# Attention phase: interleaving the ScalarE evacuations of transposed attention with the two exponentials of a score pair

A Trainium2 kernel in raw Bass, reviewed for correctness before it was run.

## The reference

~~~python
import math
import jax, jax.numpy as jnp
from jax import lax
import numpy as np
D_MODEL = 1024
BATCH = 1
SEQ = 2048
DEPTH = 1
PL_DIM = 256
MIX_WIDTH = D_MODEL
DIFF_WIDTH = MIX_WIDTH // 2
RWKV_WIDTH = MIX_WIDTH - DIFF_WIDTH
DIFF_HEAD_DIM = 64
DIFF_HEADS = DIFF_WIDTH // (2 * DIFF_HEAD_DIM)
RWKV_HEAD = 64
RWKV_HEADS = RWKV_WIDTH // RWKV_HEAD
D_DECAY_LORA = 64
D_AAA_LORA = 64
D_GATE_LORA = 160
IN_COLS = 3 * DIFF_WIDTH + 3 * RWKV_WIDTH
ROPE_THETA = 10000.0
Q_BLOCK = 128
NORM_EPS = 1e-6
SUBLN_EPS = 1e-5
GN_EPS = 64e-5
N_GROUPS = 4
EXPERTS_PER_GROUP = 8
N_EXPERTS = N_GROUPS * EXPERTS_PER_GROUP
TOP_K = 2
D_EXPERT = 512
MOE_BLOCK = 128
MAX_POS_OFFSET = 1024
kernel_name = "hymba_diffattn_rwkv7_hmoe_block"
def rms_norm(x, g, eps=NORM_EPS):
    xf = x.astype(jnp.float32)
    y = xf * lax.rsqrt(jnp.mean(xf * xf, axis=-1, keepdims=True) + eps)
    return (y * g.astype(jnp.float32)).astype(x.dtype)
def token_shift(z):
    return jnp.pad(z, ((0, 0), (1, 0), (0, 0)))[:, :-1]
def rope_tables(positions):
    half = DIFF_HEAD_DIM // 2
    inv_freq = ROPE_THETA ** (-jnp.arange(half, dtype=jnp.float32) / half)
    ang = positions.astype(jnp.float32)[..., None] * inv_freq
    return jnp.cos(ang), jnp.sin(ang)
def apply_rope(t, cos, sin):
    c = cos[:, :, None, None, :]
    s = sin[:, :, None, None, :]
    t1, t2 = jnp.split(t.astype(jnp.float32), 2, axis=-1)
    return jnp.concatenate([t1 * c - t2 * s, t2 * c + t1 * s], axis=-1).astype(t.dtype)
def diff_attention(q, k, v, lam, out_g, lam_init):
    B, S = q.shape[0], q.shape[1]
    scale = DIFF_HEAD_DIM ** -0.5
    outs = []
    for start in range(0, S, Q_BLOCK):
        end = start + Q_BLOCK
        qb = q[:, start:end]
        kb = k[:, :end]
        vb = v[:, :end]
        s = jnp.einsum('bqhmd,bkhmd->bhmqk', qb, kb,
                       preferred_element_type=jnp.float32) * scale
        causal = jnp.arange(start, end)[:, None] >= jnp.arange(end)[None, :]
        s = jnp.where(causal, s, -jnp.inf)
        prob = jax.nn.softmax(s, axis=-1)
        attn = prob[:, :, 0] - lam * prob[:, :, 1]
        outs.append(jnp.einsum('bhqk,bkhe->bqhe', attn.astype(v.dtype), vb))
    o = jnp.concatenate(outs, axis=1)
    o = rms_norm(o, out_g, SUBLN_EPS) * (1.0 - lam_init)
    return o.reshape(B, S, DIFF_WIDTH)
def rwkv7_scan(r, w, k, v, a, b):
    B, S, H, N = r.shape
    def step(state, inp):
        r_t, w_t, k_t, v_t, a_t, b_t = inp
        sa = jnp.einsum('bhvk,bhk->bhv', state, a_t)
        state = (state * w_t[:, :, None, :] + sa[..., None] * b_t[:, :, None, :]
                 + v_t[..., None] * k_t[:, :, None, :])
        y = jnp.einsum('bhvk,bhk->bhv', state, r_t)
        return state, y
    xs = tuple(jnp.moveaxis(t, 1, 0) for t in (r, w, k, v, a, b))
    s0 = jnp.zeros((B, H, N, N), jnp.float32)
    _, y = lax.scan(step, s0, xs)
    return jnp.moveaxis(y, 0, 1)
def rwkv7_time_mix(h, zr, zk, zv, mu_rkv, mu_wag, w0, w1, w2, a0, a1, a2,
                   g1, g2, k_k, k_a, r_k, gn_w, gn_b):
    B, S, _ = h.shape
    H, N = RWKV_HEADS, RWKV_HEAD
    f32 = jnp.float32
    r = zr + (token_shift(zr) - zr) * mu_rkv[0]
    k = zk + (token_shift(zk) - zk) * mu_rkv[1]
    v = zv + (token_shift(zv) - zv) * mu_rkv[2]
    dh = token_shift(h) - h
    xw = h + dh * mu_wag[0]
    xa = h + dh * mu_wag[1]
    xg = h + dh * mu_wag[2]
    w_log = -jax.nn.softplus(-(w0 + jnp.tanh(xw @ w1) @ w2).astype(f32)) - 0.5
    decay = jnp.exp(-jnp.exp(w_log))
    a = jax.nn.sigmoid((a0 + (xa @ a1) @ a2).astype(f32))
    g = (jax.nn.sigmoid(xg @ g1) @ g2).astype(f32)
    def heads(t):
        return t.reshape(B, S, H, N).astype(f32)
    r, k, v, decay, a = heads(r), heads(k), heads(v), heads(decay), heads(a)
    kk = k * k_k.reshape(H, N).astype(f32)
    kk = kk * lax.rsqrt(jnp.maximum(jnp.sum(kk * kk, axis=-1, keepdims=True), 1e-24))
    k = k * (1.0 + (a - 1.0) * k_a.reshape(H, N).astype(f32))
    y = rwkv7_scan(r, decay, k, v, -kk, kk * a)
    mu = jnp.mean(y, axis=-1, keepdims=True)
    var = jnp.mean(jnp.square(y - mu), axis=-1, keepdims=True)
    y = ((y - mu) * lax.rsqrt(var + GN_EPS)).reshape(B, S, H * N)
    y = y * gn_w.astype(f32) + gn_b.astype(f32)
    bonus = jnp.sum(r * k * r_k.astype(f32), axis=-1, keepdims=True) * v
    y = y + bonus.reshape(B, S, H * N)
    return (y * g).astype(h.dtype)
def hier_moe(h, w_group, w_expert_router, w_gate, w_up, w_down):
    B, S, D = h.shape
    T = B * S
    xt = h.reshape(T, D)
    g_logits = (xt @ w_group).astype(jnp.float32)
    g_prob = jax.nn.softmax(g_logits, axis=-1)
    g_sel = jnp.argmax(g_logits, axis=-1)
    g_w = jnp.take_along_axis(g_prob, g_sel[:, None], axis=1)[:, 0]
    e_logits_all = jnp.einsum('td,gde->tge', xt, w_expert_router).astype(jnp.float32)
    e_logits = jnp.take_along_axis(e_logits_all, g_sel[:, None, None], axis=1)[:, 0]
    top_v, top_i = lax.top_k(e_logits, TOP_K)
    e_w = jax.nn.softmax(top_v, axis=-1) * g_w[:, None]
    expert_id = g_sel[:, None].astype(jnp.int32) * EXPERTS_PER_GROUP + top_i.astype(jnp.int32)
    A = T * TOP_K
    flat_e = expert_id.reshape(A)
    flat_tok = jnp.repeat(jnp.arange(T, dtype=jnp.int32), TOP_K)
    flat_w = e_w.reshape(A)
    order = jnp.argsort(flat_e)
    se = flat_e[order]
    counts = jnp.bincount(flat_e, length=N_EXPERTS)
    starts = jnp.cumsum(counts) - counts
    pcounts = (counts + MOE_BLOCK - 1) // MOE_BLOCK * MOE_BLOCK
    pends = jnp.cumsum(pcounts)
    pstarts = pends - pcounts
    dest = pstarts[se] + (jnp.arange(A) - starts[se])
    n_blocks = -(-A // MOE_BLOCK) + N_EXPERTS
    P = n_blocks * MOE_BLOCK
    buf_tok = jnp.full((P,), T, jnp.int32).at[dest].set(flat_tok[order])
    buf_w = jnp.zeros((P,), jnp.float32).at[dest].set(flat_w[order])
    block_e = jnp.minimum(
        jnp.searchsorted(pends, jnp.arange(n_blocks) * MOE_BLOCK, side='right'),
        N_EXPERTS - 1).astype(jnp.int32)
    x_pad = jnp.concatenate([xt, jnp.zeros((1, D), xt.dtype)], axis=0)
    xb = x_pad[buf_tok].reshape(n_blocks, MOE_BLOCK, D)
    def expert_block(args):
        xblk, e = args
        return (jax.nn.silu(xblk @ w_gate[e]) * (xblk @ w_up[e])) @ w_down[e]
    yb = lax.map(expert_block, (xb, block_e)).reshape(P, D)
    yb = yb.astype(jnp.float32) * buf_w[:, None]
    y = jax.ops.segment_sum(yb, buf_tok, num_segments=T + 1)[:T]
    return y.astype(h.dtype).reshape(B, S, D)
def setup_inputs(seed: int = 0) -> dict:
    key = jax.random.key(seed)
    ks = iter(jax.random.split(key, 48))
    L, D = DEPTH, D_MODEL
    def nrm(shape, scale):
        return jax.random.normal(next(ks), shape, jnp.float32) * scale
    def gain(shape):
        return 1.0 + nrm(shape, 0.02)
    def unif(shape):
        return jax.random.uniform(next(ks), shape, jnp.float32)
    x = nrm((BATCH, SEQ, D), 1.0)
    p = nrm((DEPTH, BATCH, SEQ, PL_DIM), 1.0)
    positions = (jnp.arange(SEQ, dtype=jnp.int32)[None, :]
                 + jax.random.randint(next(ks), (BATCH, 1), 0, MAX_POS_OFFSET, dtype=jnp.int32))
    return {
        "x": x,
        "p": p,
        "positions": positions,
        "attn_norm_g": gain((L, D)),
        "w_in": nrm((L, D, IN_COLS), D ** -0.5),
        "q_norm_g": gain((L, DIFF_HEAD_DIM)),
        "k_norm_g": gain((L, DIFF_HEAD_DIM)),
        "lambda_q1": nrm((L, DIFF_HEAD_DIM), 0.1),
        "lambda_k1": nrm((L, DIFF_HEAD_DIM), 0.1),
        "lambda_q2": nrm((L, DIFF_HEAD_DIM), 0.1),
        "lambda_k2": nrm((L, DIFF_HEAD_DIM), 0.1),
        "diff_out_g": gain((L, 2 * DIFF_HEAD_DIM)),
        "mu_rkv": unif((L, 3, RWKV_WIDTH)),
        "mu_wag": unif((L, 3, D)),
        "w0": jnp.linspace(-6.0, -1.0, RWKV_WIDTH, dtype=jnp.float32)[None, :] + nrm((L, RWKV_WIDTH), 0.1),
        "w_lora_a": nrm((L, D, D_DECAY_LORA), D ** -0.5),
        "w_lora_b": nrm((L, D_DECAY_LORA, RWKV_WIDTH), 0.1 * D_DECAY_LORA ** -0.5),
        "a0": nrm((L, RWKV_WIDTH), 0.1),
        "a_lora_a": nrm((L, D, D_AAA_LORA), D ** -0.5),
        "a_lora_b": nrm((L, D_AAA_LORA, RWKV_WIDTH), 0.5 * D_AAA_LORA ** -0.5),
        "g_lora_a": nrm((L, D, D_GATE_LORA), D ** -0.5),
        "g_lora_b": nrm((L, D_GATE_LORA, RWKV_WIDTH), D_GATE_LORA ** -0.5),
        "k_k": 0.85 + nrm((L, RWKV_WIDTH), 0.02),
        "k_a": 1.0 + nrm((L, RWKV_WIDTH), 0.02),
        "r_k": nrm((L, RWKV_HEADS, RWKV_HEAD), 0.1),
        "gn_w": gain((L, RWKV_WIDTH)),
        "gn_b": nrm((L, RWKV_WIDTH), 0.02),
        "w_out": nrm((L, MIX_WIDTH, D), MIX_WIDTH ** -0.5),
        "moe_norm_g": gain((L, D)),
        "w_group": nrm((L, D, N_GROUPS), D ** -0.5),
        "w_expert_router": nrm((L, N_GROUPS, D, EXPERTS_PER_GROUP), D ** -0.5),
        "w_gate": nrm((L, N_EXPERTS, D, D_EXPERT), D ** -0.5),
        "w_up": nrm((L, N_EXPERTS, D, D_EXPERT), D ** -0.5),
        "w_down": nrm((L, N_EXPERTS, D_EXPERT, D), D_EXPERT ** -0.5),
        "w_pl": nrm((L, PL_DIM, D), PL_DIM ** -0.5),
        "pl_norm_g": gain((L, D)),
        "pl_gate_norm_g": gain((L, D)),
        "w_pl_gate": nrm((L, D, D), D ** -0.5),
    }
def reference(x, p, positions, attn_norm_g, w_in, q_norm_g, k_norm_g, lambda_q1, lambda_k1,
              lambda_q2, lambda_k2, diff_out_g, mu_rkv, mu_wag, w0, w_lora_a, w_lora_b, a0,
              a_lora_a, a_lora_b, g_lora_a, g_lora_b, k_k, k_a, r_k, gn_w, gn_b, w_out,
              moe_norm_g, w_group, w_expert_router, w_gate, w_up, w_down, w_pl, pl_norm_g,
              pl_gate_norm_g, w_pl_gate):
    B, S, _ = x.shape
    cos, sin = rope_tables(positions)
    split_at = [DIFF_WIDTH, 2 * DIFF_WIDTH, 3 * DIFF_WIDTH,
                3 * DIFF_WIDTH + RWKV_WIDTH, 3 * DIFF_WIDTH + 2 * RWKV_WIDTH]
    for i in range(DEPTH):
        lam_init = 0.8 - 0.6 * math.exp(-0.3 * i)
        hn = rms_norm(x, attn_norm_g[i])
        z = hn @ w_in[i]
        dq, dk, dv, zr, zk, zv = jnp.split(z, split_at, axis=-1)
        q = apply_rope(rms_norm(dq.reshape(B, S, DIFF_HEADS, 2, DIFF_HEAD_DIM), q_norm_g[i]), cos, sin)
        k = apply_rope(rms_norm(dk.reshape(B, S, DIFF_HEADS, 2, DIFF_HEAD_DIM), k_norm_g[i]), cos, sin)
        v = dv.reshape(B, S, DIFF_HEADS, 2 * DIFF_HEAD_DIM)
        lam = (jnp.exp(jnp.sum(lambda_q1[i].astype(jnp.float32) * lambda_k1[i].astype(jnp.float32)))
               - jnp.exp(jnp.sum(lambda_q2[i].astype(jnp.float32) * lambda_k2[i].astype(jnp.float32)))
               + lam_init)
        o_diff = diff_attention(q, k, v, lam, diff_out_g[i], lam_init)
        o_rwkv = rwkv7_time_mix(hn, zr, zk, zv, mu_rkv[i], mu_wag[i], w0[i], w_lora_a[i],
                                w_lora_b[i], a0[i], a_lora_a[i], a_lora_b[i], g_lora_a[i],
                                g_lora_b[i], k_k[i], k_a[i], r_k[i], gn_w[i], gn_b[i])
        x = x + jnp.concatenate([o_diff, o_rwkv], axis=-1) @ w_out[i]
        x = x + hier_moe(rms_norm(x, moe_norm_g[i]), w_group[i], w_expert_router[i],
                         w_gate[i], w_up[i], w_down[i])
        gate = jax.nn.sigmoid(rms_norm(x, pl_gate_norm_g[i]) @ w_pl_gate[i])
        x = x + rms_norm(p[i] @ w_pl[i], pl_norm_g[i]) * gate
    return x
_drawn_inputs = setup_inputs
def setup_inputs(seed=0):
    import zlib
    import numpy as np
    out = dict(_drawn_inputs(seed))
    spreads = {}
    factors = {'q_norm_g': 2.943,
     'k_norm_g': 2.819,
     'lambda_q2': 4.537,
     'lambda_k2': 8.0,
     'diff_out_g': 9.477,
     'w_lora_a': 7.415,
     'w_lora_b': 7.273,
     'k_k': 23.039,
     'k_a': 4.166,
     'gn_w': 14.055,
     'gn_b': 16.136,
     'pl_norm_g': 24.354,
     'pl_gate_norm_g': 22.543,
     'lambda_q1': 8.0,
     'lambda_k1': 8.0,
     'moe_norm_g': 4.365}
    for name, (base, spread) in spreads.items():
        noise = np.random.default_rng([zlib.crc32(name.encode()), seed]).standard_normal(out[name].shape)
        drawn = base * np.exp(spread * noise) if base else spread * noise
        out[name] = __import__('jax').numpy.asarray(drawn.astype(out[name].dtype))
    for name, factor in factors.items():
        out[name] = (out[name] * factor).astype(out[name].dtype)
    return out
~~~

## The kernel before

This version passed the check below.

Parts that the change does not touch are left out, as marked.

~~~python
import math
from contextlib import ExitStack, nullcontext
import numpy as np
import concourse.bass as bass
from concourse import mybir
F32 = mybir.dt.float32
I32 = mybir.dt.int32
BF16 = mybir.dt.bfloat16
U32 = mybir.dt.uint32
ALU = mybir.AluOpType
ACT = mybir.ActivationFunctionType
AX = mybir.AxisListType
P = 128
SEQ, D = 2048, 1024
TILES = SEQ // P
KD = D // P
QKV = 1536
RW = 512
NORM_EPS = 1e-6
R_W, R_A, R_G = 64, 64, 160
R_ALL = R_W + R_A + R_G
DH = 64
ROPE_THETA = 10000.0
ROUND = 1.5 * 2.0 ** 23
TWO_PI = (6.28125, 1.9350051879882812e-03, 3.019916050561733e-07)
BANK = 512
# ... lines 27 to 34 left out
def phase_project(nc, t, ident):
    with ExitStack() as ctx:
        sb = lambda n, s, d=F32: ctx.enter_context(nc.sbuf_tensor(n, s, d))
        sems = []
        def sem(name):
            sems.append(t["semctx"].enter_context(nc.semaphore(name)))
# ... lines 41 to 75 left out
        ps = lambda n, s: ctx.enter_context(nc.psum_tensor(n, s, F32))
# ... lines 77 to 95 left out
        def _(sp):
# ... lines 97 to 115 left out
            def tile(i, j, s, last, load):
# ... lines 117 to 119 left out
                for c in range(2, 9):
                    if c == 2:
                        dst = t["v"][bass.ds(i * P, P), :]
                    elif c < 6:
                        dst = t["zr"][bass.ds(i * P + 1, P), (c - 3) * BANK:(c - 2) * BANK]
                    else:
                        dst = t["lo"][c - 6, bass.ds(i * P, P), :]
                    sp.wait_ge(staged[c], i + 1)
# ... lines 128 to 221 left out
        def _(dve):
# ... lines 223 to 235 left out
            dve.drain()
            nc.vector.tensor_scalar(ang, ang, math.pi, -math.pi, ALU.min, ALU.max).then_inc(s_ang, 1)
            dve.drain()
            nc.vector.scalar_tensor_tensor(turns, ang, -1.0, ang, ALU.mult, ALU.max).then_inc(s_ang, 1)
            dve.wait_ge(s_wl, 6 * 16)
            for k in range(KD):
# ... lines 242 to 261 left out
            def tile(i, j, s, last):
                if not last:
                    make_hn(i + 1, j + s, 1 - s)
                def evac(c):
# ... lines 266 to 268 left out
                    if c < 6:
                        nc.vector.tensor_copy(stage[c], pZ[:, c % 3, :]).then_inc(ev[c], 1)
                        if c >= 2:
                            dve.wait_ge(ev[c], i + 1)
                            dve.sem_inc(staged[c], 1)
                    else:
                        nc.vector.tensor_tensor(stage[c], pZ[:, c % 3, :], bias[:, c - 6, :], ALU.add).then_inc(ev[c], 1)
                evac(1)
# ... lines 277 to 308 left out
        def _(pe):
# ... lines 310 to 319 left out
            def tile(i, j, s, last_tile):
# ... lines 321 to 328 left out
                def free_bank(c):
                    if c < 3:
                        pe.wait_ge(ev[c + 6], i)
                    else:
                        pe.wait_ge(ev[c - 3], i + 1)
                def chunk(c):
# ... lines 335 to 369 left out
def phase_constants(nc, t, ident):
    with ExitStack() as ctx:
        s_id = t["semctx"].enter_context(nc.semaphore("C_ident"))
        s_z = t["semctx"].enter_context(nc.semaphore("C_zero_row"))
        zero = ctx.enter_context(nc.sbuf_tensor("zero_row", [1, QKV], F32))
# ... lines 375 to 386 left out
HEADS = 4
SUBLN_EPS = 1e-5
LAM_INIT = 0.8 - 0.6 * math.exp(0.0)
MASKED = -1e30
WIDE = BANK + BANK // 2
def phase_attention(nc, t, ident, spent=()):
    G = HEADS * TILES
    HEAD = [g // TILES for g in range(G)]
    ROW = [g % TILES if HEAD[g] % 2 == 0 else TILES - 1 - g % TILES for g in range(G)]
    KEYS = [(i + 1) * P for i in ROW]
    CH = [-(-w // WIDE) for w in KEYS]
    EDGE = [[(c * (KEYS[g] // P) // CH[g]) * P for c in range(CH[g] + 1)] for g in range(G)]
    W = [[EDGE[g][c + 1] - EDGE[g][c] for c in range(CH[g])] for g in range(G)]
    PAIRS = [(g, c) for g in range(G) for c in range(CH[g])]
    PAIR0 = [sum(CH[:g]) for g in range(G + 1)]
    N = len(PAIRS)
    UN = [-(-w // BANK) for w in KEYS]
    U = [[min(BANK, KEYS[g] - u * BANK) for u in range(UN[g])] for g in range(G)]
    UNIT0 = [sum(UN[:g]) for g in range(G + 1)]
    MULTI = [sum(n > 1 for n in CH[:g]) for g in range(G + 1)]
    def combined_beside(n):
        if n == N:
            return [(G - 1, u) for u in range(UN[G - 1])]
        g, c = PAIRS[n]
        if g == 0:
            return []
        a, b = -(-c * UN[g - 1] // CH[g]), -(-(c + 1) * UN[g - 1] // CH[g])
        return [(g - 1, u) for u in range(a, b)]
    with ExitStack() as ctx:
        sb = lambda n, s, d=F32: ctx.enter_context(nc.sbuf_tensor(n, s, d))
        sem = lambda n: t["semctx"].enter_context(nc.semaphore(n))
        ps = lambda n, s: ctx.enter_context(nc.psum_tensor(n, s, F32))
        kT = sb("kT_all", [P, HEADS, TILES, P]); qT = sb("qT_all", [P, HEADS, TILES, P])
        v = sb("v_all", [P, HEADS, TILES, P])
        prob = [[sb(f"prob{s}{m}", [P, TILES * P]) for m in range(2)] for s in range(2)]
        aT = [sb(f"attnT{s}", [P, BANK]) for s in range(2)]
        o_n = [sb(f"o_over_den{s}", [P, P]) for s in range(4)]; o_st = [sb(f"o_stage{s}", [P, P]) for s in range(2)]
        sq_junk = sb("o_sq", [P, 2, P])
        mask = sb("causal_mask", [P, P]); mask_h = sb("causal_mask_half", [P, P], BF16); ident_h = sb("ident_half", [P, P], BF16)
        nmax = [sb(f"neg_max{s}", [P, 3, 2]) for s in range(2)]
        sums = [sb(f"prob_sums{s}", [P, 3, 2]) for s in range(2)]
        fac = [sb(f"chunk_factor{s}", [P, 2, 2]) for s in range(2)]; part_sum = sb("scaled_sums", [P, 2, 2])
        den = sb("denominator", [P, 2]); rden = [sb(f"inv_denominator{s}", [P, 2]) for s in range(4)]
        kap = sb("map_ratio", [P, 3])
        oss = sb("o_sumsq", [P, 4]); ors = sb("o_rstd", [P, 1]); oms = sb("o_ms", [P, 1])
        pw = sb("o_consts", [P, 3])
        lamn = sb("neg_lam", [P, 1])
        lp = sb("lam_params", [P, 4, DH]); lprod = sb("lam_prod", [P, 2, DH]); lsum = sb("lam_sum", [P, 2]); lexp = sb("lam_exp", [P, 2])
        og = sb("o_gain", [P, P])
        pS = [ps(f"p_scores{s}", [P, 3 * BANK]) for s in range(2)]; pT = ps("p_attnT", [P, BANK]); pO = ps("p_o", [P, P])
        k_in = [sem(f"B_k{n}") for n in range(HEADS + 3)]; v_in = [sem(f"B_v{n}") for n in range(HEADS + 3)]; par_in = sem("B_par")
        consts = sem("B_consts"); half = sem("B_half"); gained = sem("B_gain"); lam_s = sem("B_lam_sum"); lam_e = sem("B_lam_exp")
        s_done = sem("B_scores"); tail_done = sem("B_scores_tail"); max_done = sem("B_max"); exp_done = sem("B_exp")
        fac_done = sem("B_factor"); resc_done = sem("B_rescaled")
        attn_done = sem("B_attn"); T_done = sem("B_attnT_psum"); Tc_done = sem("B_attnT")
        pv_done = sem("B_pv"); on_done = sem("B_o_over_den"); oss_done = sem("B_oss"); o_done = sem("B_o")
        o_out = [sem(f"B_out{s}") for s in range(2)]
        block = ctx.enter_context(nc.Block())
        def part(h, row):
            return row // 4 if h == 0 else h + 3
        def scores_of(n, w):
            step = BANK if w <= BANK else WIDE
            return pS[n % 2][:, 0:2 * step].rearrange("p (m k) -> p m k", m=2)[:, :, 0:w]
        @block.sync
        def _(sp):
            def rows_of(name, h, a, b):
                return t[name][a * P:b * P, h * P:(h + 1) * P].rearrange("(t p) n -> p t n", p=P)
            def load(h, a, b):
                n = part(h, a)
                sp.dma_start(kT[:, h, a:b, :], rows_of("kT", h, a, b)).then_inc(k_in[n], 16)
                sp.dma_start(qT[:, h, a:b, :], rows_of("qT", h, a, b)).then_inc(k_in[n], 16)
                sp.dma_start(v[:, h, a:b, :], rows_of("v", h, a, b)).then_inc(v_in[n], 16)
            load(0, 0, 4)
            for k, name in enumerate(("lambda_q1", "lambda_k1", "lambda_q2", "lambda_k2")):
                sp.dma_start(lp[:, k, :], t[name].partition_broadcast(P)).then_inc(par_in, 16)
            sp.dma_start(og[:], t["diff_out_g"].partition_broadcast(P)).then_inc(par_in, 16)
            for a in range(4, TILES, 4):
                load(0, a, a + 4)
            for h in range(1, HEADS):
                load(h, 0, TILES)
            for g in range(G):
                sp.wait_ge(o_done, g + 1)
                sp.dma_start(t["mix"][ROW[g] * P:(ROW[g] + 1) * P, HEAD[g] * P:(HEAD[g] + 1) * P], o_st[g % 2][:]).then_inc(o_out[g % 2], 16)
            for s in spent:
                sp.sem_clear(s)
            for s in range(2):
                sp.wait_ge(o_out[s], 16 * (G // 2))
        @block.gpsimd
        def _(pool):
            for n, c in enumerate((1.0 / P, SUBLN_EPS, -0.5)):
                pool.memset(pw[:, n:n + 1], c)
            pool.memset(mask[:], 0.0)
            pool.drain()
            pool.affine_select(out=mask[:], in_=mask[:], compare_op=ALU.is_ge, fill=MASKED, base=0,
                               pattern=[[-1, P]], channel_multiplier=1).then_inc(consts, 1)
            pool.drain()
            pool.wait_ge(gained, 1)
            for g in range(G):
                o = o_n[g % 4]
                pool.wait_ge(oss_done, g + 1)
                pool.tensor_scalar(oms[:], oss[:, g % 4:g % 4 + 1], pw[:, 0:1], pw[:, 1:2], ALU.mult, ALU.add)
                pool.drain()
                pool.tensor_tensor(ors[:], oms[:], pw[:, 2:3], ALU.pow)
                if g >= 2:
                    pool.wait_ge(o_out[g % 2], (g // 2) * 16)
                pool.tensor_tensor(o_st[g % 2][:], o[:], og[:], ALU.mult)
                pool.drain()
                pool.tensor_scalar(o_st[g % 2][:], o_st[g % 2][:], ors[:], None, ALU.mult).then_inc(o_done, 1)
        @block.scalar
        def _(act):
            act.wait_ge(lam_s, 1)
            nc.scalar.activation(lexp[:], lsum[:], ACT.Exp).then_inc(lam_e, 1)
            def exp(n, m):
                g, c = PAIRS[n]
                act.wait_ge(max_done, n + 1)
                nc.scalar.activation(prob[g % 2][m][:, EDGE[g][c]:EDGE[g][c + 1]], scores_of(n, W[g][c])[:, m, :], ACT.Exp,
                                     bias=nmax[g % 2][:, c, m:m + 1], accum_out=sums[g % 2][:, c, m:m + 1]).then_inc(exp_done, 1)
            def rescale(g):
                c = CH[g] - 1
                for m in range(2):
                    nc.scalar.activation(fac[g % 2][:, 0:c, m], nmax[g % 2][:, 0:c, m], ACT.Exp,
                                         bias=nmax[g % 2][:, c, m:m + 1], scale=-1.0).then_inc(fac_done, 1)
                act.wait_ge(exp_done, 2 * PAIR0[g + 1])
                act.wait_ge(fac_done, 2 * MULTI[g] + 2)
                for j in range(c):
                    p0 = prob[g % 2][0][:, EDGE[g][j]:EDGE[g][j + 1]]
                    last = nc.scalar.activation(p0, p0, ACT.Copy, scale=fac[g % 2][:, j, 0:1])
                last.then_inc(resc_done, 1)
            def copy_aT(g, u):
                n = UNIT0[g] + u
                act.wait_ge(T_done, n + 1)
                if n >= 2:
                    act.wait_ge(pv_done, n - 1)
                nc.scalar.copy(aT[n % 2][:, 0:U[g][u]], pT[:, 0:U[g][u]]).then_inc(Tc_done, 1)
            def take_o(g):
                act.wait_ge(pv_done, UNIT0[g + 1])
                if g >= 4:
                    act.wait_ge(o_done, g - 3)
                nc.scalar.activation(o_n[g % 4][:], pO[:], ACT.Copy, scale=rden[g % 4][:, 0:1]).then_inc(on_done, 1)
            def turned(n):
                for h, u in combined_beside(n):
                    copy_aT(h, u)
                    if u == 0 and h >= 1:
                        take_o(h - 1)
            for n in range(N):
                if n >= 1:
                    turned(n - 1)
                exp(n, 0)
                exp(n, 1)
                g, c = PAIRS[n]
                if c >= 1 and c == CH[g] - 1:
                    rescale(g)
            turned(N - 1)
            turned(N)
            take_o(G - 1)
        @block.vector
        def _(dve):
            dve.wait_ge(par_in, 16 * 5)
            dve.wait_ge(consts, 1)
            nc.vector.tensor_copy(mask_h[:], mask[:])
            nc.vector.tensor_copy(ident_h[:], ident[:]).then_inc(half, 1)
            nc.vector.tensor_tensor(lprod[:, 0, :], lp[:, 0, :], lp[:, 1, :], ALU.mult)
            nc.vector.tensor_tensor(lprod[:, 1, :], lp[:, 2, :], lp[:, 3, :], ALU.mult)
            nc.vector.tensor_scalar(og[:], og[:], 1.0 - LAM_INIT, None, ALU.mult).then_inc(gained, 1)
            dve.drain()
            nc.vector.tensor_reduce(lsum[:], lprod[:], AX.X, ALU.add).then_inc(lam_s, 1)
            dve.wait_ge(lam_e, 1)
            nc.vector.tensor_tensor(lamn[:], lexp[:, 1:2], lexp[:, 0:1], ALU.subtract)
            dve.drain()
            nc.vector.tensor_scalar(lamn[:], lamn[:], -LAM_INIT, None, ALU.add)
            dve.drain()
            def maxima(n):
                g, c = PAIRS[n]
                now = nmax[g % 2][:, c, :]
                dve.wait_ge(s_done, n + 1)
                if c == 0:
                    nc.vector.tensor_reduce(now, scores_of(n, W[g][c]), AX.X, ALU.max, negate=True).then_inc(max_done, 1)
                else:
                    nc.vector.tensor_reduce(now, scores_of(n, W[g][c]), AX.X, ALU.max, negate=True)
                    dve.drain()
                    nc.vector.tensor_tensor(now, now, nmax[g % 2][:, c - 1, :], ALU.min).then_inc(max_done, 1)
            def ratios(g):
                c, r = CH[g] - 1, rden[g % 4]
                dve.wait_ge(exp_done, 2 * PAIR0[g + 1])
                d = sums[g % 2][:, c, :]
                if c:
                    dve.wait_ge(fac_done, 2 * MULTI[g] + 2)
                    nc.vector.tensor_tensor(part_sum[:, 0:c, :], fac[g % 2][:, 0:c, :], sums[g % 2][:, 0:c, :], ALU.mult)
                    for j in range(c):
                        dve.drain()
                        nc.vector.tensor_tensor(den[:], d, part_sum[:, j, :], ALU.add)
                        d = den[:]
                    dve.drain()
                nc.vector.reciprocal(r[:], d)
                dve.drain()
                nc.vector.scalar_tensor_tensor(kap[:, c:c + 1], d[:, 0:1], r[:, 1:2], lamn[:], ALU.mult, ALU.mult)
                dve.drain()
                if c:
                    nc.vector.tensor_scalar(kap[:, 0:c], fac[g % 2][:, 0:c, 1], kap[:, c:c + 1], None, ALU.mult)
                    dve.drain()
                    dve.wait_ge(resc_done, MULTI[g] + 1)
            def combine(g, u):
                a, b = u * BANK, u * BANK + U[g][u]
                for j in range(CH[g]):
                    lo, hi = max(a, EDGE[g][j]), min(b, EDGE[g][j + 1])
                    if lo < hi:
                        p0, p1 = prob[g % 2][0][:, lo:hi], prob[g % 2][1][:, lo:hi]
                        last = nc.vector.scalar_tensor_tensor(p0, p1, kap[:, j:j + 1], p0, ALU.mult, ALU.add)
                last.then_inc(attn_done, 1)
            def square_sum(g):
                o = o_n[g % 4][:]
                dve.wait_ge(on_done, g + 1)
                nc.vector.tensor_tensor_reduce(sq_junk[:, g % 2, :], o, o, 1.0, 0.0, ALU.mult, ALU.add, oss[:, g % 4:g % 4 + 1]).then_inc(oss_done, 1)
            for n in range(N + 1):
                if n < N:
                    maxima(n)
                for g, u in combined_beside(n):
                    if u == 0:
                        ratios(g)
                    combine(g, u)
                if n >= 1:
                    for g, u in combined_beside(n - 1):
                        if u == 0 and g >= 1:
                            square_sum(g - 1)
            for g in (G - 2, G - 1):
                dve.drain()
                square_sum(g)
        @block.tensor
        def _(pe):
            pe.wait_ge(half, 1)
            def scores(n):
                g, c = PAIRS[n]
                h, w, out = HEAD[g], W[g][c], scores_of(n, W[g][c])
                diag = c == CH[g] - 1
                pe.wait_ge(k_in[part(h, ROW[g])], 32)
                if n >= 2:
                    pe.wait_ge(exp_done, 2 * n - 2)
                def product(m, a, b, stop):
                    r = slice(DH * m, DH * m + DH)
                    k0 = (EDGE[g][c] + a) // P
                    return nc.tensor.matmul(out[:, m, a:b], qT[r, h, ROW[g], :], kT[r, h, k0:k0 + (b - a) // P, :], start=True, stop=stop)
                def add(m, what):
                    return nc.tensor.matmul(out[:, m, w - P:w], ident_h[:], what[:], start=False, stop=True)
                if w <= BANK:
                    for m in range(2):
                        last = product(m, 0, w, not diag)
                    if diag:
                        for m in range(2):
                            last = add(m, mask_h)
                else:
                    mid = WIDE - BANK
                    tail = product(0, BANK, w, not diag)
                    if diag:
                        tail = add(0, mask_h)
                    tail.then_inc(tail_done, 1)
                    product(1, mid, w, not diag)
                    product(0, 0, BANK, True)
                    pe.wait_ge(tail_done, sum(W[x][y] > BANK for x, y in PAIRS[:n]) + 1)
                    last = product(1, 0, mid, True)
                    if diag:
                        last = add(1, mask_h)
                last.then_inc(s_done, 1)
            def turn(g, u):
                n = UNIT0[g] + u
                pe.wait_ge(attn_done, n + 1)
                if n >= 1:
                    pe.wait_ge(Tc_done, n)
                for b in range(U[g][u] // P):
                    last = nc.tensor.transpose(pT[:, b * P:(b + 1) * P], prob[g % 2][0][:, u * BANK + b * P:u * BANK + (b + 1) * P], ident[:])
# ... lines 656 to 670 left out
            for n in range(N + 1):
                if n + 1 < N:
                    scores(n + 1)
                for unit in combined_beside(n):
                    turn(*unit)
                    if before:
# ... lines 677 to 679 left out
HV = 8
CK = 64
DECAY = math.exp(-0.5)
GN_EPS = 64e-5
LEVELS = (1, 2, 4, 8, 16, 32)
class Events:
    def __init__(self, sem, names):
        self.sem, self.at = sem, {n: k + 1 for k, n in enumerate(names)}
        assert len(self.at) == len(names)
        self.n, self.seen = len(names), 0
    def value(self, name, step):
        return self.nth(self.at[name], step)
# ... lines 692 to 696 left out
AB = "ab"
PE_JOBS = (["cum", "G3a", "G3b", "G1a", "G1b", "Tr0a", "Tr0b", "Wa", "X1a", "X1b", "Wb", "TX1a", "TX1b", "G2a", "G2b",
# ... lines 699 to 701 left out
PREP_JOBS = ("cum", "pc", "T0", "T1", "T2", "T3")
TAIL = ("Wa", "Wb", "MN0", "MN1", "RT0", "RT1", "Y0", "S0", "S1", "Ya", "Yb", "sqy", "s1", "yc", "s2", "yn", "ysum", "rsy", "out")
PREP = PREP_JOBS + ("P", "cumsb", "Pex", "sqk", "vcopy", "kp", "ssk", "kkn", "Ah", "Bh", "bon", "T_init", "rkv", "kk0", "rsk", "ex", "b", "Kh", "Rh", "rk", "bv")
ACT_EV = ["P", "cumsb", "Tr0a", "Tr0b", "Wa", "X1a", "X1b", "Wb", "sqk", "Tr1a", "Tr1b", "Pex", "X2a", "X2b", "Y0", "Tr2a", "Tr2b",
          "X3a", "X3b", "Tr3a", "Tr3b", "D", "sqy", "pc", "X4a", "X4b", "vcopy", "Tr4a", "T0", "Tr4b", "T1", "X5a", "T2", "X5b", "T3", "Tr5"]
DVE_EV = ["G3a", "G3b", "G1a", "G1b", "TX1a", "TX1b", "G2a", "G2b", "kp", "ssk", "MN0", "MN1", "kkn", "RT0", "RT1", "TX2a", "TX2b", "S0",
          "S1", "TX3a", "TX3b", "Ya", "Yb", "s1", "yc", "Ah", "Bh", "s2", "TX4a", "TX4b", "bon", "yn", "TX5"]
POOL_EV = ["rkv", "kk0", "rsk", "ex", "b", "Kh", "Rh", "rk", "T_init", "rsy", "bv", "out"]
MAIN_JOBS = [n for n in PE_JOBS if n not in PREP_JOBS]
BANKS = 6
CHUNKS = (slice(0, CK), slice(CK, 2 * CK))
def phase_rwkv(nc, t, ident):
    with ExitStack() as ctx:
        sb = lambda n, s, d=F32: ctx.enter_context(nc.sbuf_tensor(n, s, d))
        sem = lambda n: t["semctx"].enter_context(nc.semaphore(n))
        two = lambda n, s, d=F32: [sb(f"{n}{k}", s, d) for k in range(2)]
        assert len(MAIN_JOBS) % BANKS == 0
        z = two("c_z", [P, 3 * RW]); rkv = two("c_rkv", [P, 3 * RW])
        sig = two("c_sig", [P, RW]); a = two("c_a", [P, RW]); g = two("c_g", [P, RW])
# ... lines 721 to 725 left out
        AD = two("c_AD", [P, 2, HV, DH])
# ... lines 727 to 730 left out
        T = two("c_T", [P, HV, CK])
        TT = two("c_TT", [P, HV, CK]); X = sb("c_X", [P, HV, CK])
        WU = sb("c_WU", [P, HV, 2, DH]); RpT = sb("c_RpT", [P, 4, P]); Y0 = sb("c_Y0", [P, RW])
        MT = sb("c_MT", [P, 2, 4, DH]); NN = sb("c_NN", [P, 2, 4, DH]); St = sb("c_Stmp", [P, 4, DH])
        S = [two(f"c_S{k}", [P, 4, DH]) for k in range(2)]
        y = sb("c_y", [P, RW]); s1 = sb("c_s1", [P, HV]); s2 = sb("c_s2", [P, HV]); rsy = sb("c_rsy", [P, HV]); yo = sb("c_yo", [P, RW])
        cst = sb("c_consts", [P, 4, HV]); tiny = sb("c_tiny", [P, HV])
        maskG = sb("c_maskG", [P, 2, P]); maskC = sb("c_maskC", [P, 2, CK]); i64 = sb("c_i64", [P, CK]); ind = sb("c_ind", [P, 2])
        lv = sb("c_levels", [P, len(LEVELS), CK], I32); bits = sb("c_bits", [P, 3, CK], I32)
        ps = ctx.enter_context(nc.psum_tensor("p_ring", [P, 8, BANK], F32))
        z_in = [sem(f"C_z_in{k}") for k in range(2)]; g_in = [sem(f"C_g_in{k}") for k in range(2)]; par = sem("C_params"); o_out = sem("C_out")
        cs_p = sem("C_masks"); passed = sem("C_passed")
        PE = Events(sem("C_pe"), PE_JOBS); AC = Events(sem("C_act"), ACT_EV)
        DV = Events(sem("C_dve"), DVE_EV); PO = Events(sem("C_pool"), POOL_EV)
        block = ctx.enter_context(nc.Block())
        def bank(name):
            return ps[:, MAIN_JOBS.index(name) % BANKS, :] if name in MAIN_JOBS else ps[:, BANKS + PREP_JOBS.index(name) % 2, :]
        def owner(name):
            ev = {"cum": "cumsb"}.get(name, name)
            return (AC, ev) if ev in AC.at else (DV, ev)
        def steps(eng, body):
            body(-1, 1, {"prep"}, None)
# ... lines 753 to 758 left out
        def nth(tile, j, ahead):
            return tile // 2 if isinstance(tile, int) else j + ahead
        def group(name):
            return "tail" if name in TAIL else "prep" if name in PREP else "main"
        def heads(ap):
            return ap.rearrange("p (h d) -> p h d", d=DH)
        @block.sync
        def _(sp):
            sp.dma_start(mu[:], t["mu_rkv"].rearrange("m n -> (m n)").partition_broadcast(P)).then_inc(par, 16)
            for dst, name in ((k_k, "k_k"), (k_a, "k_a"), (r_k, "r_k"), (gn_w, "gn_w"), (gn_b, "gn_b")):
                src = t[name].rearrange("h n -> (h n)") if name == "r_k" else t[name]
                sp.dma_start(dst[:], src.partition_broadcast(P)).then_inc(par, 16)
            def load(i, s):
# ... lines 772 to 804 left out
        def _(pool):
# ... lines 806 to 831 left out
            def step(i, s, what, j):
                n = 1 - s
                def ev(name, make):
                    if group(name) in what:
                        PO.in_order(name)
                        make().then_inc(PO.sem, 1)
                    else:
                        PO.in_order(name)
                        pool.drain().then_inc(PO.sem, 1)
# ... lines 841 to 871 left out
                if real:
                    pool.wait_ge(PE.sem, PE.value("Tr5", i - 1)) if not (isinstance(i, int) and i < 0) else None
                    pool.sem_inc(passed, 1)
                ev("T_init", lambda: pool.tensor_copy(T[n][:], i64[:].unsqueeze(1).broadcast_to([P, HV, CK])))
# ... lines 876 to 898 left out
        def _(act):
            act.wait_ge(cs_p, 1)
            def step(i, s, what, j):
                n = 1 - s
                def ev(name, make, *waits):
                    if group(name) in what:
# ... lines 905 to 907 left out
                        make().then_inc(AC.sem, 1)
                    else:
                        AC.in_order(name)
                        act.drain().then_inc(AC.sem, 1)
                def evac(name, out, src=None, waits=()):
                    b = bank(name)
                    ev(name, lambda: nc.scalar.copy(out, src(b) if src else b), (PE, name), *waits)
                def four(b):
                    return b.rearrange("p (h n) -> p h n", h=4)
# ... lines 917 to 924 left out
                if "prep" in what:
                    act.wait_ge(PE.sem, PE.value("cum", i))
                    act.wait_ge(PO.sem, PO.value("Rh", i - 1)) if not (isinstance(i, int) and i < 0) else None
                    act.wait_ge(DV.sem, DV.value("Bh", i - 1)) if not (isinstance(i, int) and i < 0) else None
                    nc.scalar.activation(Pt[:], bank("cum"), ACT.Exp, scale=-DECAY)
                ev("P", lambda: nc.scalar.activation(iP[:], bank("cum"), ACT.Exp, scale=DECAY))
# ... lines 931 to 970 left out
        def _(dve):
# ... lines 972 to 975 left out
            dve.drain()
            for b in range(len(LEVELS)):
                nc.vector.tensor_scalar(lv[:, b, :], bits[:, 2, :], b, None, ALU.logical_shift_right)
                nc.vector.tensor_scalar(bits[:, 1, :], bits[:, 0, :], b, 1, ALU.logical_shift_right, ALU.bitwise_and)
# ... lines 980 to 985 left out
            def step(i, s, what, j):
                n = 1 - s
                started = not (isinstance(i, int) and i < 0)
                def ev(name, make, *waits):
                    if group(name) in what:
# ... lines 991 to 995 left out
                        make().then_inc(DV.sem, 1)
                    else:
                        DV.in_order(name)
                        dve.drain().then_inc(DV.sem, 1)
# ... lines 1000 to 1026 left out
                if "prep" in what:
                    dve.wait_ge(AC.sem, AC.value("sqk", i))
                    nc.vector.tensor_reduce(ssk[:], heads(sq[:]), AX.X, ALU.add)
                    dve.drain()
                ev("ssk", lambda: nc.vector.tensor_scalar(ssk[:], ssk[:], 1e-24, None, ALU.max))
                for c in range(2):
                    def mn():
# ... lines 1034 to 1043 left out
                def state(c):
                    def make():
                        nc.vector.tensor_tensor(St[:], bank(f"S{c}")[:, 0:4 * DH].rearrange("p (a d) -> p a d", d=DH), NN[:, c, :, :], ALU.add)
                        dve.drain()
                        dst = S[n][1] if c == 0 else S[s][0]
                        return nc.vector.tensor_tensor(dst[:], St[:], pc[n][:, :, c:c + 1].broadcast_to([P, 4, DH]), ALU.mult)
                    ev(f"S{c}", make, (PE, f"S{c}"))
# ... lines 1051 to 1080 left out
        def _(pe):
            pe.wait_ge(cs_p, 1)
            def step(i, s, what, j):
                n = 1 - s
                first = isinstance(i, int) and i < 0
                def ready(names, waits):
                    asked = list(waits)
                    for name in names:
                        ring, size = (MAIN_JOBS, BANKS) if name in MAIN_JOBS else (PREP_JOBS, 2)
                        k = ring.index(name)
                        e, other = owner(ring[k - size])
                        if k >= size or not first:
                            asked.append((e, other, 0 if k >= size else 1))
                    for e in (AC, DV, PO):
                        at_ = [(-back, e.at[other]) for who, other, back in asked if who is e]
                        if at_:
                            back, n_ = max(at_)
                            pe.wait_ge(e.sem, e.nth(n_, i + back))
                    pe.sem_inc(passed, 1)
# ... lines 1100 to 1157 left out
                def tr(level, f):
                    chunked(f"Tr{level}{f}", hs_of(f), lambda b, h, r: nc.tensor.matmul(cols(b, h // 2, CK), T[s][r, h, :], i64[r, :], start=True, stop=True),
                            (DV, ("G3" if level == 0 else f"TX{level}") + f, 0))
                def x_(level, f):
                    chunked(f"X{level}{f}", hs_of(f), lambda b, h, r: nc.tensor.matmul(cols(b, h // 2, CK), AR1[s][r, h, 0, :], T[s][r, h, :], start=True, stop=True),
                            (DV, ("G1" if level == 1 else f"TX{level - 1}") + f, 0))
                def tx(level, f):
                    chunked(f"TX{level}{f}", hs_of(f), lambda b, h, r: nc.tensor.matmul(cols(b, h // 2, CK), TT[s][r, h, :], X[r, h, :], start=True, stop=True),
# ... lines 1166 to 1183 left out
                def s_(c):
                    each(f"S{c}", range(HV), lambda b, h: nc.tensor.matmul(b[at(h), (h // 2) * DH:(h // 2 + 1) * DH], MT[at(h), c, h // 2, :], S[n][c][at(h), h // 2, :], start=True, stop=True),
                         (DV, f"MN{c}", 0), *(((DV, "S0", 0),) if c else ((DV, "S1", 1),)))
                def y_(b, k, n_):
                    j, c, rows = n_ // 2, n_ % 2, slice(DH * k, DH * k + DH)
# ... lines 1189 to 1218 left out
GROUPS, PER_GROUP = 4, 8
EXPERTS = GROUPS * PER_GROUP
DX = 512
KX = DX // P
BLOCKS = 2 * SEQ // P + EXPERTS
SLOTS = 3
PRELOADED = SLOTS - 1
LOW = -3e38
PL = 256
# ... lines 1228 to 1235 left out
def known(i):
    return i if isinstance(i, int) else None
def load_expert(sp, t, weights, e, s, w_in):
    for w, name in zip(weights, ("w_gate", "w_up", "w_down")):
        sp.dma_start(w[:, s], t[name][bass.ds(e, 1)].rearrange("o (k p) n -> p (o k) n", p=P)).then_inc(w_in[s], 16)
F32R = mybir.dt.float32r
PARTS = ((0, 0), (0, 1), (1, 0))
# ... lines 1243 to 1246 left out
def matmul_split(nc, out, lhsT, rhs, steps, start=True, stop=True):
    for k in range(steps):
        for n, (a, b) in enumerate(PARTS):
            last = nc.tensor.matmul(out, lhsT(a, k), rhs(b, k), start=(start and k == 0 and n == 0),
                                    stop=(stop and k == steps - 1 and n == len(PARTS) - 1))
    return last
class Rsqrt:
# ... lines 1254 to 1269 left out
def phase_out(nc, t, ident, logits):
    with ExitStack() as ctx:
        sb = lambda n, s, d=F32: ctx.enter_context(nc.sbuf_tensor(n, s, d))
        sem = lambda n: t["semctx"].enter_context(nc.semaphore(n))
# ... lines 1274 to 1279 left out
        ps = lambda n, s: ctx.enter_context(nc.psum_tensor(n, s, F32))
# ... lines 1281 to 1441 left out
def phase_route(nc, t, logits, wts, dest, ids, tab, ends, order, weights, w_in, scratch):
    with ExitStack() as ctx:
        sb = lambda n, s, d=F32: ctx.enter_context(nc.sbuf_tensor(n, s, d))
        sem = lambda n: t["semctx"].enter_context(nc.semaphore(n))
        E = EXPERTS
# ... lines 1447 to 1465 left out
        ps_i = ctx.enter_context(nc.psum_tensor("pr_ids", [P, BANK], F32))
        ps_r = ctx.enter_context(nc.psum_tensor("pr_rank", [P, BANK], F32)); ps_t = ctx.enter_context(nc.psum_tensor("pr_total", [P, BANK], F32))
# ... lines 1468 to 1507 left out
        def _(dve):
# ... lines 1509 to 1517 left out
            for i in range(TILES):
                v.max(gmax[:, i, :], g8[:, i, :])
            dve.drain()
            for i in range(TILES):
# ... lines 1522 to 1539 left out
            for i in range(TILES):
                v.max(emax[:, i, :], em[:, i, :])
            dve.drain()
            for i in range(TILES):
# ... lines 1544 to 1624 left out
            for table, values in ((order_f, iota[0:1, 0:E]), (ends_f, bend1[:])):
# ... lines 1626 to 1628 left out
                dve.drain()
            v.tensor_tensor_scan(bend1[:], ones[0:1, 0:E], ends_f[:], 0.0, ALU.mult, ALU.max)
            v.tensor_copy(order[:], order_f[:])
            dve.drain()
# ... lines 1633 to 1665 left out
def phase_experts(nc, t, ident, ids, tab, ends, order, weights, s_w, w_plg):
    with ExitStack() as ctx:
        sb = lambda n, s, d=F32: ctx.enter_context(nc.sbuf_tensor(n, s, d))
        sem = lambda n: t["semctx"].enter_context(nc.semaphore(n))
# ... lines 1670 to 1673 left out
        ps = lambda n, s: ctx.enter_context(nc.psum_tensor(n, s, F32))
# ... lines 1675 to 1683 left out
        def _(sp):
# ... lines 1685 to 1701 left out
            for s in range(SLOTS):
                sp.wait_ge(s_w[s], 3 * 16 * len(range(s, EXPERTS, SLOTS)) + 16)
            sp.wait_ge(s_plg, 16)
        def steps(eng, body):
# ... lines 1706 to 1841 left out
def phase_final(nc, t, ident, wq, wts, dest):
    with ExitStack() as ctx:
        sb = lambda n, s, d=F32: ctx.enter_context(nc.sbuf_tensor(n, s, d))
        sem = lambda n: t["semctx"].enter_context(nc.semaphore(n))
# ... lines 1846 to 1853 left out
        ps = lambda n, s: ctx.enter_context(nc.psum_tensor(n, s, F32))
# ... lines 1855 to 2061 left out
def block_kernel(nc, a):
    with ExitStack() as ctx:
        sb = lambda n, s, d=F32: ctx.enter_context(nc.sbuf_tensor(n, s, d))
        dram = lambda n, s, d=F32: nc.dram_tensor(n, s, d).ap()
# ... lines 2066 to 2072 left out
        phase_constants(nc, t, ident)
        with ExitStack() as early:
            t["semctx"] = early
            spent = phase_project(nc, t, ident)
            t["semctx"] = ctx
# ... lines 2078 to 2082 left out
        w_in = [ctx.enter_context(nc.semaphore(f"E_weights_in{s}")) for s in range(SLOTS)]
        w_plg = sb("w_pl_gate_sb", [P, KD, D])
        with ExitStack() as moe:
            msb = lambda n, s, d=F32: moe.enter_context(nc.sbuf_tensor(n, s, d))
# ... lines 2087 to 2092 left out
INPUTS = ["x", "p", "positions", "attn_norm_g", "w_in", "q_norm_g", "k_norm_g", "lambda_q1", "lambda_k1", "lambda_q2", "lambda_k2",
# ... lines 2094 to 2096 left out
def kernel(**inputs):
# ... lines 2098 to 2103 left out
    for name in INPUTS:
        arr = _np.ascontiguousarray(inputs[name])
        arrays[f"in_{name}_dram"] = arr
        aps[name] = nc.dram_tensor(f"in_{name}_dram", arr.shape, _mybir.dt.from_np(arr.dtype), kind="ExternalInput").ap()
    aps["out"] = nc.dram_tensor("out_dram", (1, SEQ, D), F32, kind="ExternalOutput").ap()
# ... lines 2109 to 2111 left out
~~~

## The change

In the attention phase ScalarE runs both exponentials of each score pair, and it also copies transposed attention units out of PSUM. Until now all copies belonging to the previous pair ran before the first exponential. The change passes `turned` an explicit list of units and moves the last unit of a multi-unit list between `exp(n, 0)` and `exp(n, 1)`. ScalarE can then start the first exponential while TensorE is still transposing that unit, instead of waiting for it.

~~~diff
--- before.py
+++ after.py
@@ -522,23 +522,25 @@
                 act.wait_ge(pv_done, UNIT0[g + 1])
                 if g >= 4:
                     act.wait_ge(o_done, g - 3)
                 nc.scalar.activation(o_n[g % 4][:], pO[:], ACT.Copy, scale=rden[g % 4][:, 0:1]).then_inc(on_done, 1)
-            def turned(n):
-                for h, u in combined_beside(n):
+            def turned(units):
+                for h, u in units:
                     copy_aT(h, u)
                     if u == 0 and h >= 1:
                         take_o(h - 1)
             for n in range(N):
-                if n >= 1:
-                    turned(n - 1)
+                units = combined_beside(n - 1) if n >= 1 else []
+                early = max(len(units) - 1, 1)
+                turned(units[:early])
                 exp(n, 0)
+                turned(units[early:])
                 exp(n, 1)
                 g, c = PAIRS[n]
                 if c >= 1 and c == CH[g] - 1:
                     rescale(g)
-            turned(N - 1)
-            turned(N)
+            turned(combined_beside(N - 1))
+            turned(combined_beside(N))
             take_o(G - 1)
         @block.vector
         def _(dve):
             dve.wait_ge(par_in, 16 * 5)
~~~

## The check

The check is the build for the chip, then a run in the instruction-level simulator with its race detector on. The run must end, and the outputs must be finite and agree with the reference within bounds. The ways it can end:

A. it passes
B. a data race: two accesses to the same memory (SBUF, PSUM or DRAM) that nothing orders, a PSUM bank conflict among them
C. a semaphore race: a wait that different increments can meet, or an increment or clear that is not ordered with a wait and can change what the wait sees
D. deadlock or hang: instructions wait on each other for ever, whether the build finds the cycle, the simulator stops, or the run times out
E. NaN or inf turns up in an output or on the way
F. wrong values: finite, but they differ from the reference by more than the check allows
G. a read of memory that was never written or still holds another tile's data, or an access out of bounds
H. the build refuses the kernel: no space, an operand or instruction that the hardware rules do not allow, or a check of the builder such as low-precision accumulation
I. the chip stops the program with an error

## The review, before the run

Only the ScalarE program order changes. The question is which dependencies were carried by that order rather than by a semaphore.

**Split sizes.** Rows 0-5 have `CH` 1, rows 6-11 have 2 and rows 12-15 have 3; `UN` is ceil((row+1)/4). Neighbouring groups differ by at most one row, so `combined_beside` returns at most two units. With two units, `early = 1` and the second unit's copy follows `exp(n, 0)`. With one or none, nothing moves.

**Deadlock, closed.** `exp(n, 0)` waits on `max_done >= n + 1`, which needs `scores(n)`. TensorE issues `scores(n)` at loop step n-1, ahead of the turns beside n-1. Of the exponentials, `scores(n)` needs only those counted by `exp_done >= 2n - 2`. VectorE's work before `maxima(n)` needs exponentials up to pair n-2 and `take_o` calls from earlier steps. `take_o` follows unit u == 0, which is always first in its list, so its place relative to `exp(n, 0)` is unchanged.

**Semaphore counts, closed.** `Tc_done`, `on_done`, `exp_done`, `fac_done` and `resc_done` get the same increments in the same order within each semaphore. The last two `turned` calls cover the same units as before.

**`pT`, `aT`, `pO`, closed.** `copy_aT` still waits on `T_done` and `pv_done`. The next `turn` still waits on `Tc_done`.

**`nmax`, `sums`, `prob[..][1]`, closed.** Their VectorE readers for group g-2 precede `maxima(n)` in VectorE order, and `max_done` covers them.

**`prob[g % 2][0]`, the place of least trust.** `combine` leaves the combined attention in this buffer, and `turn` on TensorE reads it. Two groups later `exp(n, 0)` overwrites it. Its only explicit wait is `act.wait_ge(max_done, n + 1)`, which says nothing about turns: `scores(n)` is issued before the turns beside n-1.

In the old order the protection was indirect. At the first pair of group g, `turned(n - 1)` copied every last unit of group g-2. Each copy did `act.wait_ge(T_done, n + 1)`, so TensorE had finished reading before ScalarE reached the exponential. The new order drops that guarantee for the late unit.

This matters where the last pair of g-1 has two units and the late unit's columns meet chunk 0 of g:

- Ascending row 5: the late unit of row 4 reads [512, 640). Row 6's first chunk writes [0, 384). No overlap.
- Descending row 11: the late unit of row 12 reads [1536, 1664). Row 10's first chunk writes [0, 640). No overlap.
- Descending row 4: the late unit of row 5 reads [512, 768). Row 3 writes [0, 512). No overlap.
- Descending row 3: the late unit of row 4 reads [512, 640). Row 2 writes [0, 384). No overlap.
- Descending row 5: the late unit of row 6 reads [512, 896). Row 4 has `CH` 1 and `EDGE` [0, 640]. **Overlap on [512, 640).**

The last case occurs in head 1 with groups 25, 26 and 27 (rows 6, 5 and 4). Groups 25 and 27 share parity, hence the same `prob[1][0]`. Pair 54 is (26, 0) and carries units 70 and 71, which are (25, 0) and (25, 1).

ScalarE at n = 55 copies unit 70, runs `take_o(24)`, then runs `exp(55, 0)`, which writes `prob[1][0][:, 0:640]`. Only afterwards does it wait for `T_done >= 72`. `turn(25, 1)` transposes `prob[1][0][:, 512:896]` after `attn_done >= 72` and `Tc_done >= 71`. That second wait is released by the copy of unit 70, so both instructions become ready at about the same time.

Neither waits for the other in either direction. `take_o(24)` waits only for products of group 24. Head 3 repeats the pattern with groups 57 to 59 (pair 115, unit 151). The Trainium skill's "Trainium Architecture — The Big Picture" states that engines run independently and order only through semaphores.

If the write wins, 128 keys of group 25 receive another row's unnormalised probabilities. The values would be finite but wrong. The race detector should report the unordered write and read first.

Middle pairs are safe, because their late unit belongs to group g-1 in the buffer of the other parity.

Chances: A 4%, B 89%, C 1%, D 1%, E 0.5%, F 3%, G 0.5%, H 0.5%, I 0.5%.
Forecast: B.

## The result

The version failed with a data race.

~~~text
RaceCondition: Single-core race (core 0)
WRITE(prob10) without proper synchronization with prior op READ(prob10) which is PE instruction #2125, but this WRITE is only synchronized with PE instructions through #2124.
Prior Instruction I-6437 :  PE Matmult wait:S[B_attnT]>=71 out=[dt.float32@p_attnT_set:[[512, 128], [1, 128]]] in=[dt.float32@ident_set:[[128, 128], [1, 128]], dt.float32@prob10_set+512:[[2048, 128], [1, 128]]] start_tensor_calc=True stop_tensor_calc=True is_transpose=True tile_size=(128, 128) tile_position=(0, 0) 
Current Instruction I-3177 : ACT Activation wait:S[B_max]>=56 out=[dt.float32@prob10_set:[[2048, 128], [1, 640]], dt.float32@prob_sums1_set:[[6, 128], [1, 1]]] in=[dt.float32@p_scores1_set:[[1536, 128], [1, 640]], dt.float32@neg_max1_set:[[6, 128], [1, 1]], 1, 0] func=ActivationFunctionType.Exp  update:S[B_exp]++1
~~~

## The repair

A later version passed the same check. Against the failing version:

~~~diff
--- before.py
+++ after.py
@@ -493,18 +493,20 @@
                 pool.drain()
                 pool.tensor_scalar(o_st[g % 2][:], o_st[g % 2][:], ors[:], None, ALU.mult).then_inc(o_done, 1)
         @block.scalar
         def _(act):
             act.wait_ge(lam_s, 1)
             nc.scalar.activation(lexp[:], lsum[:], ACT.Exp).then_inc(lam_e, 1)
             def exp(n, m):
                 g, c = PAIRS[n]
                 act.wait_ge(max_done, n + 1)
+                if c == 0 and g >= 2:
+                    act.wait_ge(T_done, UNIT0[g - 1])
                 nc.scalar.activation(prob[g % 2][m][:, EDGE[g][c]:EDGE[g][c + 1]], scores_of(n, W[g][c])[:, m, :], ACT.Exp,
                                      bias=nmax[g % 2][:, c, m:m + 1], accum_out=sums[g % 2][:, c, m:m + 1]).then_inc(exp_done, 1)
             def rescale(g):
                 c = CH[g] - 1
                 for m in range(2):
                     nc.scalar.activation(fac[g % 2][:, 0:c, m], nmax[g % 2][:, 0:c, m], ACT.Exp,
                                          bias=nmax[g % 2][:, c, m:m + 1], scale=-1.0).then_inc(fac_done, 1)
                 act.wait_ge(exp_done, 2 * PAIR0[g + 1])
                 act.wait_ge(fac_done, 2 * MULTI[g] + 2)
~~~

## Why

**The fault.** `combine` leaves a group's attention in `prob[g % 2][0]`, and TensorE transposes it from there. Two groups later `exp(n, 0)` writes the same buffer. Its only wait is `act.wait_ge(max_done, n + 1)`.

That wait covers VectorE, and TensorE up to `scores(n)`. It does not cover the transposes beside pair n-1, because `scores(n + 1)` is issued ahead of `turn(*unit)` in the same TensorE loop trip.

Before the change, `turned(n - 1)` ran ahead of `exp(n, 0)`. Each `copy_aT` did `act.wait_ge(T_done, n + 1)`, so ScalarE had already waited for every unit of group g-2 when it reached the first chunk of group g. Those waits were written for reading `pT`, but they also protected `prob`. The change moved the last unit of a two-unit list behind `exp(n, 0)` with `turned(units[early:])`, and its wait moved with it.

**The arithmetic of the message.**
- A head has 6·1 + 6·2 + 4·3 = 30 pairs and 4·(1+2+3+4) = 40 units.
- Head 1 runs its rows downwards, so groups 25, 26 and 27 are rows 6, 5 and 4.
- `PAIR0[26]` is 30 + 12 + 12 = 54, so pair 54 is (26, 0) and pair 55 is (27, 0).
- `UNIT0[25]` is 40 + 16 + 12 + 2 = 70, so group 25 has units 70 and 71, both beside pair 54.
- The write waits for `S[B_max]>=56`, so n = 55. It covers 640 columns of `prob10`: row 4 has `KEYS` 640 in one chunk.
- The read waits for `S[B_attnT]>=71` and starts at `prob10_set+512`. It is the first transpose of `turn(25, 1)`, with n = 71.
- The common columns are [512, 640).

On ScalarE the order is copy of unit 70, `take_o(24)`, `exp(55, 0)`, then copy of unit 71 with its wait for `T_done >= 72`. On TensorE `turn` makes the transposes of unit 71 wait for `attn_done >= 72` and `Tc_done >= 71`. Nothing orders the read before the write. The detector says the write is synchronised through PE instruction #2124, and the read is #2125, the next one.

**The repair.** Two lines in `exp` remove the fault:

`if c == 0 and g >= 2:` / `act.wait_ge(T_done, UNIT0[g - 1])`

For g = 27 the threshold is `UNIT0[26]` = 72, which is exactly the completion of unit 71. In general it requires every unit of group g-2 to be transposed before the first chunk of group g is written. Later chunks follow in ScalarE order.

This is a cure: it adds the missing edge from the last reader to the next writer. The passing run agrees. For `exp(n, 1)` the wait adds nothing, since `exp(n, 0)` has already met it.

No cycle arises. In ScalarE order, the copy of unit 70 stands before the new wait, and it releases `Tc_done >= 71`. In VectorE order, `combine(25, 1)` stands before `maxima(55)`.

The repair gives back part of the intended overlap. At the first pair of a group, `exp(n, 0)` again waits for the late transpose, and only the late copy stays deferred. At later pairs the full overlap remains.

**What is not settled.** The lines with the attention-value products are left out, so which instruction #2124 is cannot be shown. The message reports this one place, so the like-shaped place at pair 115 and unit 151 in head 3 rests on the same count. Whether the simulated values were wrong is not shown.

## On a chip

Yes, it could: if the exponential reached columns 512-639 before the transpose had read them, group 25 would multiply its values with another row's unnormalised probabilities, finite and without an error. This rests on the code and on the Trainium skill's "Trainium Architecture — The Big Picture", which says that engines run in parallel, are ordered only by semaphores, and that unsynchronised access to shared memory is a real hazard. How often the write would win on a chip is not run.

## The review in hindsight

The review named the fault and the letter. The deciding step was to ask what `act.wait_ge(max_done, n + 1)` proves, and to answer that it "says nothing about turns" because `scores(n)` is issued before the turns beside pair n-1. It then noticed that the old protection came from the `T_done` wait inside `copy_aT`, which the change had moved.

The second useful step was to compute column ranges for each place where a two-unit list meets the first chunk of a group. Four of the five do not overlap; stopping after the first few could have led to a forecast of a pass. The fifth gave pair 55, unit 71 and columns [512, 640), all of which the tool message confirms.

One small flaw: "both instructions become ready at about the same time" is not shown, since `take_o(24)` stands between the copy of unit 70 and the exponential. The review also says that `take_o(24)` waits only for products, but the code adds `act.wait_ge(o_done, g - 3)`. The verdict is not affected by either; the absence of an ordering is enough.

## What to carry to other kernels

When instructions on one engine are reordered, list the waits that move with them and ask what each later instruction got from them besides its own operands. A wait written to guard a PSUM read can also be the only thing that keeps an SBUF buffer from being overwritten under another engine's read. For each buffer in rotation, find the wait, ahead of the write on the writing engine, whose count implies that each earlier reader on another engine has finished. Where chunk sizes vary from trip to trip, compute the overlap at every boundary, because one row size can race while its neighbours do not.
